# A change to a kernel

A Trainium2 kernel in raw Bass. Each change is traced through the code before it is run; then its result is given, and at the end why.

## The inputs

From the reference program:

~~~python
D_MODEL = 2048
BATCH = 1
SEQ = 512
DEPTH = 1
CHUNK = 64
N_PREV_CHUNKS = 8
BAND = N_PREV_CHUNKS + 1
REL_CLIP = 128
A_HEADS = 8
A_HEAD_DIM = 128
A_WIDTH = A_HEADS * A_HEAD_DIM
LRU_WIDTH = 512
LRU_BLOCKS = 8
LRU_BLOCK_DIM = LRU_WIDTH // LRU_BLOCKS
CONV_WIDTH = 4
LRU_C = 8.0
N_MEM = 256
C_HEADS = 4
C_HEAD_DIM = 128
C_WIDTH = C_HEADS * C_HEAD_DIM
MIX_WIDTH = A_WIDTH + LRU_WIDTH + C_WIDTH
IN_WIDTH = 3 * A_WIDTH + 2 * LRU_WIDTH + C_WIDTH
N_BRANCHES = 3
PEER_HEADS = 8
N_KEYS = 128
N_EXPERTS = N_KEYS * N_KEYS
PEER_QDIM = 256
PEER_HALF = PEER_QDIM // 2
PEER_TOPK = 16
TOK_BLOCK = 128
EPS = 1e-6
NEG = -1e30
kernel_name = "hybrid_chunk_attn_rglru_memxattn_peer"
~~~

The reference program's inputs, by name, type and shape:

~~~text
x: float32 [1, 512, 2048]
mem: float32 [1, 256, 2048]
norm1_g: float32 [2048]
w_in: float32 [2048, 4608]
attn_q_norm_g: float32 [128]
attn_k_norm_g: float32 [128]
rel_bias: float32 [8, 257]
conv_w: float32 [4, 512]
conv_b: float32 [512]
lru_wa: float32 [8, 64, 64]
lru_ba: float32 [512]
lru_wx: float32 [8, 64, 64]
lru_bx: float32 [512]
lru_lambda: float32 [512]
mem_norm_g: float32 [2048]
w_mem_kv: float32 [2048, 1024]
xq_norm_g: float32 [128]
xk_norm_g: float32 [128]
w_gate: float32 [2048, 6144]
b_gate: float32 [6144]
w_branch: float32 [2048, 2048]
w_o: float32 [2048, 2048]
norm2_g: float32 [2048]
w_peer_q: float32 [2048, 2048]
peer_keys: float32 [8, 2, 128, 128]
peer_u: float32 [16384, 2048]
peer_v: float32 [16384, 2048]
~~~

## The kernel

This version passes the check below. Parts that the changes do not touch are left out, as marked.

~~~python
from contextlib import ExitStack
import concourse.bass as bass
import numpy as np
from concourse import mybir
F32 = mybir.dt.float32
U32 = mybir.dt.uint32
F32R = mybir.dt.float32r
ALU = mybir.AluOpType
ACT = mybir.ActivationFunctionType
AX_X = mybir.AxisListType.X
P = 128
D = 2048
KC = D // P
S = 512
TT = S // P
MEM = 256
MT = MEM // P
CHUNK = 64
HA = 8
HC = 4
DH = 128
LC = 4
TAPS = 4
CLIP = 128
NREL = 2 * CLIP + 1
EXT = 3 * P
PH = 8
NKEYS = 128
TOPK = 16
JG = 8
NG = NKEYS // JG
ND = S - P
TG = TT - 1
TB = 32
NTB = ND // TB
HT = TB // 4
PAIRS = PH * TOPK
EPS = 1e-6
NEG = -1e30
LOWEST = -3.0e38
SCALE = float(DH) ** -0.5
SLOTS = 4
T_MK = 0
T_MV = T_MK + HC
T_QK = T_MV + 4
N_QK = 2 * HA + HC
T_LRU = T_QK + N_QK
T_V = T_LRU + 2 * LC
T_MIX = T_V + 8
T_WO = T_MIX + 4 * KC
T_PQ = T_WO + KC
S_LRU = T_LRU - T_QK
S_V = T_V - T_QK
S_MIX = T_MIX - T_QK
S_WO = S_MIX + 3 * KC
T_EXP = T_PQ + 2 * PH
class Steps:
    def __init__(self, eng, sem):
        self.eng, self.sem, self.start, self.n, self.turn, self.per = eng, sem, 0, 0, None, 0
    def loop(self, turn, per):
        self.start, self.n, self.turn, self.per = self.start + self.n, 0, turn, per
    def end(self, turns):
        assert self.n == self.per, (self.n, self.per)
        self.start, self.n, self.turn = self.start + turns * self.per, 0, None
    def did(self, ins):
        ins.then_inc(self.sem, 1)
        self.n += 1
        return self.n
    def wait(self, n=None):
        n = self.start + (self.n if n is None else n)
        self.eng.wait_ge(self.sem, n if self.turn is None else self.turn * self.per + n)
def hybrid_block(nc, x_t, mem_t, g1, g2, gmem, head_g, w_memk, w_memv, w_qk, w_lru_in, w_v, rel_rev,
                 lru_w, lru_vec, w_mix, b_gate, w_o, w_pq, keys, w_exp, u_rows, v_rows, out_t):
    ctx = ExitStack()
    with ctx:
        def sb(name, shape, dt=F32):
            return ctx.enter_context(nc.sbuf_tensor(name, shape, dt))
        def sem(name):
            return ctx.enter_context(nc.semaphore(name))
        ones = sb("ones", [P, P])
        ident = sb("ident", [P, P])
# ... lines 82 to 86 left out
        sp = sb("sp", [P, 6, LC])
        eps = sb("eps", [P, 1])
        rext = sb("rext", [HA, EXT])
        smax = sb("smax", [P, TT])
        nmax = sb("nmax", [P, TT])
        ssum = sb("ssum", [P, TT])
        rinv = sb("rinv", [P, TT])
        QM, KV, QC, GL, XL = 0, 4096, 12288, 14336, 16384
        MK, MV, TZ, Z = 18448, 19472, 20496, 22544
        base = -(-nc.sbuf_base // 64) * 64
        def place(name, kib, dims, dt=F32):
            return nc.alloc_sbuf_tensor_at(name, [P, *dims], dt, offset=base + int(kib * 1024))
# ... lines 99 to 126 left out
        def at(offset, *dims):
            n = int(np.prod(dims))
            v = arena[:, offset:offset + n]
            if len(dims) == 1:
                return v
            names = "abcd"[:len(dims)]
            return v.rearrange(f"p ({' '.join(names)}) -> p {' '.join(names)}", **dict(zip(names[1:], dims[1:])))
# ... lines 134 to 136 left out
        qT = at(QM, HA, S)
        kT = at(KV, HA, S)
        vA = at(KV + 4096, TT, HA * DH)
        qkc = at(QC, HC, S)
        gl = at(GL, LC, S)
        xl = at(XL, LC, S + TAPS - 1)
        mk = at(MK, HC, MEM)
        mv = at(MV, MT, HC * DH)
# ... lines 145 to 150 left out
        la = at(TZ + 1024, S)
        lr = at(TZ + 1536, S)
        tb = at(TZ, HA, 2 * P)
        s_sb = at(Z, TT, S)
        pT = [at(Z + 2048 + (0, 512, 896, 1152)[kt], (TT - kt) * P) for kt in range(TT)]
        pTc = [at(Z + 2048 + 512 * kt, S) for kt in range(MT)]
        qs = at(XL, S)
        vs = at(XL + 512, TT, DH)
        merged = at(KV, KC, S)
        sig = at(Z, 3, S)
        prod = at(Z + 1536, 3, S)
# ... lines 162 to 181 left out
        grec = at(MV + 64, TT * PH)
        routeT = at(XL, 3, ND)
        bank = [ctx.enter_context(nc.psum_tensor(f"bank{i}", [P, S], F32)) for i in range(8)]
        rel_dram = nc.dram_tensor("rel_ext", [P, HA, EXT], F32)
        table_dram = nc.dram_tensor("tables", [NTB, P, NKEYS * TB], F32).ap()
        slot_in = [sem(f"slot_in{i}") for i in range(SLOTS)]
        tile_done = sem("tile_done")
# ... lines 189 to 208 left out
            sem("rel_in"), sem("rel_filled"), sem("rel_out"), sem("bias_in"), sem("bias_ok"))
        class Attention:
            def __init__(self, n):
                self.staged = sem(f"{n}_staged")
                self.scores = sem(f"{n}_scores")
                self.taken = sem(f"{n}_taken")
                self.shifted = sem(f"{n}_shifted")
                self.exped = sem(f"{n}_exped")
                self.probs = sem(f"{n}_probs")
                self.turned = sem(f"{n}_turned")
                self.probsT = sem(f"{n}_probsT")
                self.mixed = sem(f"{n}_mixed")
                self.out = sem(f"{n}_out")
        at_a, at_c = Attention("band"), Attention("cross")
# ... lines 223 to 242 left out
        out_done = sem("out_done")
        wait_held, pool_held = sem("wait_held"), sem("pool_held")
        dve_step, pool_step = sem("dve_step"), sem("pool_step")
        def head_place(t, k):
            return arena[:, bass.ds((4 * t + k) * S + (t // 4) * (QC - 2 * HA * S), S)]
        def landed(eng, tile, turn=None, per=0):
            n = 16 * (tile // SLOTS + 1)
            eng.wait_ge(slot_in[tile % SLOTS], n if turn is None else turn * (16 * (per // SLOTS)) + n)
        block = ctx.enter_context(nc.Block())
        @block.sync
        def _(sync):
            def load(tile, src, turn=None, per=0):
                if tile >= SLOTS or turn is not None:
                    n = tile - SLOTS + 1
                    sync.wait_ge(tile_done, n if turn is None else turn * per + n)
                slot = ring[tile % SLOTS][:, :, :].rearrange("p a b -> p (a b)")
                sync.dma_start(slot, src).then_inc(slot_in[tile % SLOTS], 16)
            def row(w, n):
                return w[bass.ds(n, 1)].rearrange("a p n -> p (a n)")
            sync.dma_start(memT, mem_t).then_inc(mem_in, 16)
# ... lines 263 to 269 left out
            def load_half(slot, src):
                sync.dma_start(ring[slot][:, :, :].rearrange("p a b -> p (a b)"), src).then_inc(pair_in[slot], 16)
            for k in range(2):
                sync.wait_ge(tile_done, T_MV + k + 1)
                load_half(k, w_qk[k])
            def load_pairs(w, split, first, turns):
                with sync.Fori(0, turns) as t:
                    for k in range(2):
                        sync.wait_ge(quarter_lo, 8 * t + 4 * (split + k + 1))
                        load_half(k, row(w, 2 * t + first + k))
# ... lines 280 to 298 left out
            def load_raw(m, src):
                sync.wait_ge(split_lo, m - 1)
                sync.dma_start(ring[m_slot][:, :, :].rearrange("p a b -> p (a b)"), src).then_inc(raw_in[m_slot], 16)
# ... lines 302 to 327 left out
        def _(pool):
            nc.gpsimd.memset(ident[:, :], 0.0).then_inc(pool_step, 1)
            pool.iota(iota[:, :], [[1, P]], base=0, channel_multiplier=0,
                      allow_small_or_imprecise_dtypes=True).then_inc(const_made, 1)
            pool.wait_ge(pool_step, 1)
            pool.affine_select(out=ident[:, :], in_=ident[:, :], compare_op=ALU.not_equal, fill=1.0, base=0,
                               pattern=[[-1, P]], channel_multiplier=1).then_inc(const_made, 1)
            nc.gpsimd.memset(xl[:, :, 0:TAPS - 1], 0.0).then_inc(xl_zero, 1)
            nc.gpsimd.memset(lw, 0.0).then_inc(lw_zero, 1)
            def low_part(slot, number):
                for q in range(4):
                    part = slice(4 * q, 4 * q + 4)
                    pool.wait_ge(quarter_hi, 4 * number + q + 1)
                    nc.gpsimd.tensor_tensor(p_lo[:, part, :], ring[slot][:, part, :], p_hi[:, part, :].bitcast(F32),
                                            ALU.subtract).then_inc(quarter_lo, 1)
# ... lines 343 to 345 left out
            low_part(0, S_MIX)
            pool.wait_ge(lru_ok, LC)
            pool.wait_ge(head_ok, HC + N_QK)
            pool.wait_ge(v_copied, MT + 2 * TT)
            with pool.Fori(0, HA) as h:
                pool.wait_ge(at_a.mixed, h)
                nc.gpsimd.tensor_copy(qs, qT[:, bass.ds(h, 1), :].rearrange("p a s -> p (a s)")).then_inc(at_a.staged, 1)
                nc.gpsimd.tensor_copy(vs, vA[:, :, bass.ds(h * DH, DH)]).then_inc(at_a.staged, 1)
            with pool.Fori(0, HC) as h:
                pool.wait_ge(at_c.mixed, h)
                pool.wait_ge(at_a.mixed, HA)
                nc.gpsimd.tensor_copy(qs, qkc[:, bass.ds(h, 1), :].rearrange("p a s -> p (a s)")).then_inc(at_c.staged, 1)
                nc.gpsimd.tensor_copy(vs[:, 0:MT, :], mv[:, :, bass.ds(h * DH, DH)]).then_inc(at_c.staged, 1)
            with pool.Fori(0, KC) as c:
                for slot, k in ((1, 1), (0, 2), (0, 3)):
                    low_part(slot, 3 * c + S_MIX + k)
            pool.wait_ge(merged_ok, KC)
            nc.gpsimd.memset(sumsq, 0.0).then_inc(x2_sum, 1)
            def add_square(c):
                pool.wait_ge(x2_ok, c + 1)
                pool.wait_ge(x2_sum, c + 1)
                xk = xT[:, bass.ds(c, 1), :].rearrange("p a s -> p (a s)")
                nc.gpsimd.tensor_tensor(sqx, xk, xk, ALU.mult).then_inc(x2_sq, 1)
                pool.wait_ge(x2_sq, c + 1)
                nc.gpsimd.tensor_tensor(sumsq, sumsq, sqx, ALU.add).then_inc(x2_sum, 1)
            with pool.Fori(0, KC // 2 - 1) as t:
                for k in range(2):
# ... lines 373 to 377 left out
            with pool.Fori(0, PH) as t:
                for b in range(2):
                    pool.wait_ge(split_hi, 2 * t + b + 1)
                    nc.gpsimd.tensor_tensor(w_lo[b][:, :, :], ring[b][:, :, :], w_hi[b][:, :, :].bitcast(F32),
                                            ALU.subtract).then_inc(split_lo, 1)
            for number, rows in enumerate((u_rows, v_rows)):
                with pool.Fori(0, PAIRS // 2) as t:
                    for b in range(2):
                        pool.wait_ge(gath_free, 2 * t + b + 1 + number * PAIRS)
                        nc.gpsimd.tensor_copy(g_col[b][:, :], g_idx[:, bass.ds(2 * t + b, 1)]).then_inc(gath_col, 1)
                        pool.wait_ge(gath_col, 2 * t + b + 1 + number * PAIRS)
                        pool.sem_inc(pool_held, 1)
                        pool.indirect_dma_start(grow[b][:, :], None, rows, bass.IndirectOffsetOnAxis(g_col[b][:, :], 0)
                                                ).then_inc(gath_in[b], 16)
        @block.scalar
        def _(act_e):
            def f(out, in_, func=ACT.Copy, **kw):
                return nc.scalar.activation(out, in_, func, **kw)
# ... lines 396 to 412 left out
            def head_root(n, width, number):
                act_e.wait_ge(head_ss, number)
                f(rt[n % 2][:, 0:width], bank[4 + n % 2][:, 0:width], ACT.Sqrt, scale=1.0 / DH,
                  bias=eps[:, 0:1]).then_inc(head_rt, 1)
# ... lines 417 to 436 left out
            def high_part(slot, number, tiles, used, quarters=range(4)):
                act_e.wait_ge(pair_in[slot], 16 * tiles)
                for q in quarters:
                    if q < 3:
                        act_e.wait_ge(part_used, 3 * number + q - 2)
                    else:
                        act_e.wait_ge(tile_done, used)
                    part = slice(4 * q, 4 * q + 4)
                    f(p_hi[:, part, :], ring[slot][:, part, :]).then_inc(quarter_hi, 1)
# ... lines 446 to 462 left out
            def two_ahead(n):
                high_part(n % 2, n + 2 - T_QK, (n - T_QK) // 2 + 2, n + 2)
# ... lines 465 to 474 left out
            act_e.wait_ge(lam_abs, 1)
            f(sp[:, 1, :], sp[:, 0, :], ACT.Exp, scale=-1.0).then_inc(lam_exp, 1)
            for half in range(2):
                for n in range(3):
                    two_ahead(T_V + 4 * half + n)
                act_e.wait_ge(tile_done, T_V + 4 * half + 4)
                for m in range(TT):
                    f(vA[:, m, 512 * half:512 * half + 512], bank[4 * (1 - half) + m][:, :]).then_inc(v_copied, 1)
                if half == 0:
                    two_ahead(T_V + 3)
            act_e.wait_ge(conv_ok, LC)
            for side, dst in ((0, rg), (1, ig)):
                for k in range(LC):
                    act_e.wait_ge(lru_mm, LC * side + k + 1)
                    f(dst[:, k, :], bank[LC * side + k][:, :], ACT.Sigmoid,
                      bias=lvec[:, 5 + side, k:k + 1]).then_inc(lru_sig, 1)
            act_e.wait_ge(sp_ok, 1)
            act_e.wait_ge(lru_sig, LC)
            for k in range(LC):
                f(rg[:, k, :], rg[:, k, :], ACT.Tanh, scale=sp[:, 5, k:k + 1]).then_inc(lru_tanh, 1)
            for k in range(LC):
                act_e.wait_ge(lru_m2, k + 1)
                f(rg[:, k, :], rg[:, k, :], ACT.Sqrt).then_inc(lru_mult, 1)
            act_e.wait_ge(rel_filled, 1)
            act_e.dma_start(rel_dram.ap().rearrange("p h n -> h p n"),
                            rext[:, :].unsqueeze(1).to_broadcast([HA, P, EXT])).then_inc(rel_out, 16)
            act_e.wait_ge(rel_out, 16)
            act_e.wait_ge(lru_ok, LC)
            act_e.dma_start(tb, bass.AP(rel_dram, P - 1, [[HA * EXT - 1, P], [EXT, HA], [1, 2 * P]])).then_inc(bias_in, 16)
            def attention(a, turns, tiles, s_width, exp_in):
                with act_e.Fori(0, turns) as h:
                    for q in range(TT):
                        act_e.wait_ge(a.shifted, TT * h + q + 1)
                        w = s_width(q)
                        f(s_sb[:, q, 0:w], exp_in(q, w), ACT.Exp, bias=nmax[:, q:q + 1],
                          scale=1.0 if a is at_a else SCALE, accum_out=ssum[:, q:q + 1]).then_inc(a.exped, 1)
                    for kt in range(tiles):
                        act_e.wait_ge(a.turned, tiles * h + kt + 1)
                        act_e.wait_ge(a.mixed, h)
                        dst = pT[kt] if a is at_a else pTc[kt]
                        f(dst, bank[4 + kt][:, 0:dst.shape[-1]]).then_inc(a.probsT, 1)
            attention(at_a, HA, TT, lambda q: (q + 1) * P, lambda q, w: s_sb[:, q, 0:w])
            attention(at_c, HC, MT, lambda q: MEM, lambda q, w: bank[q][:, 0:w])
            with act_e.Fori(0, KC) as c:
                for b in range(3):
                    slot, tiles = ((1, 1), (0, 2), (0, 3))[b]
# ... lines 521 to 535 left out
            act_e.wait_ge(norm_ss, 3)
            f(rt2, bank[6][:, :], ACT.Sqrt, scale=1.0 / D, bias=eps[:, 0:1]).then_inc(norm_rt, 1)
            for c in range(KC):
                act_e.wait_ge(h2_made, c + 1)
                f(h_hi[:, c, :], h2[c % 2]).then_inc(h2_hi, 1)
            def high(n, b, free):
                act_e.wait_ge(raw_in[b], 16 * (n // 2) + 16)
                if free:
                    act_e.wait_ge(tile_done, n + T_PQ - 1)
                f(w_hi[b][:, :, :], ring[b][:, :, :]).then_inc(split_hi, 1)
# ... lines 546 to 548 left out
            def queries(t, last):
                for k in range(4):
                    act_e.wait_ge(tile_done, 4 * t + T_PQ + k + 1)
                    act_e.wait_ge(pq_scores, 4 * t)
                    f(qp[:, k, :], bank[k][:, :]).then_inc(pq_copied, 1)
                    if not (last and k >= 2):
                        high_in_turn(t, k)
                    act_e.wait_ge(pq_scores, 4 * t + k + 1)
                    act_e.wait_ge(sc_free, 4 * t + k + 1)
                    f(sc[:, k, :, :], bank[4 + k][:, :].rearrange("p (a b) -> p a b", a=TT)).then_inc(sc_copied, 1)
            def high_in_turn(t, k):
                b = k % 2
                act_e.wait_ge(raw_in[b], 32 * t + 16 * (k // 2 + 1) + 16)
                act_e.wait_ge(tile_done, 4 * t + T_PQ + k + 1)
                f(w_hi[b][:, :, :], ring[b][:, :, :]).then_inc(split_hi, 1)
# ... lines 564 to 586 left out
            def experts(g, last):
                for q in range(16):
                    act_e.wait_ge(tile_done, 16 * g + T_EXP + q + 1)
                    if q < JG:
                        act_e.wait_ge(act_ok, JG * g + max(q - 1, 0))
                        f(gel[q % 2][:, :], bank[q % 4][:, 0:ND], ACT.Gelu_apprx_tanh).then_inc(u_gelu, 1)
                    if not (last and q >= 14):
                        act_e.wait_ge(raw_in[q % 2], 128 * g + 16 * (PH + q // 2 + 1) + 16)
                        f(w_hi[q % 2][:, :, :], ring[q % 2][:, :, :]).then_inc(split_hi, 1)
# ... lines 596 to 603 left out
        def _(dve):
# ... lines 605 to 619 left out
            def head_norm(n, dst, width, gain, number):
                dve.wait_ge(head_rt, number)
                r = rt[n % 2][:, 0:width]
                st.did(v.reciprocal(r, r))
                st.wait()
                v.scalar_tensor_tensor(out=dst, in0=dst, scalar=gain, in1=r, op0=ALU.mult, op1=ALU.mult
                                       ).then_inc(head_ok, 1)
# ... lines 627 to 646 left out
            def step(ins):
                st.did(ins)
                st.wait()
# ... lines 650 to 692 left out
            dve.wait_ge(bias_in, 16)
            v.memset(tb[0:CHUNK, :, 2 * P - CHUNK:], NEG).then_inc(bias_ok, 1)
            dve.wait_ge(bias_ok, 1)
            def soften(a, h, q, w):
                dve.wait_ge(a.exped, TT * h + q + 1)
                st.did(v.reciprocal(rinv[:, q:q + 1], ssum[:, q:q + 1]))
                st.wait()
                v.tensor_scalar(s_sb[:, q, 0:w], s_sb[:, q, 0:w], rinv[:, q:q + 1], None, ALU.mult).then_inc(a.probs, 1)
            with dve.Fori(0, HA) as h:
                st.loop(h, 2 * TT + 2)
                dve.wait_ge(at_a.turned, TT * h)
                for q in range(TT):
                    dve.wait_ge(at_a.scores, TT * h + q + 1)
                    near = max(q - 1, 0) * P
                    w = (q + 1) * P
                    if near:
                        st.did(v.tensor_scalar(s_sb[:, q, 0:near], bank[q][:, 0:near], SCALE,
                                               tb[:, bass.ds(h, 1), 0:1].rearrange("p a b -> p (a b)"), ALU.mult, ALU.add))
                    v.scalar_tensor_tensor(
                        out=s_sb[:, q, near:w], in0=bank[q][:, near:w], scalar=SCALE,
                        in1=tb[:, bass.ds(h, 1), 2 * P - (w - near):].rearrange("p a b -> p (a b)"),
                        op0=ALU.mult, op1=ALU.add).then_inc(at_a.taken, 1)
                    st.wait()
                    dve.wait_ge(at_a.taken, TT * h + q + 1)
                    st.did(v.reduce_max(smax[:, q:q + 1], s_sb[:, q, 0:w], AX_X))
                    st.wait()
                    v.tensor_scalar(nmax[:, q:q + 1], smax[:, q:q + 1], -1.0, None, ALU.mult).then_inc(at_a.shifted, 1)
                    if q:
                        soften(at_a, h, q - 1, q * P)
                soften(at_a, h, TT - 1, S)
                dve.wait_ge(at_a.mixed, h + 1)
                dve.wait_ge(at_a.scores, TT * h + TT)
                v.tensor_scalar(qT[:, bass.ds(h, 1), :].rearrange("p a s -> p (a s)"), bank[0][:, :], 1.0, None,
                                ALU.mult).then_inc(at_a.out, 1)
                st.end(HA)
            with dve.Fori(0, HC) as h:
                st.loop(h, 2 * TT)
                dve.wait_ge(at_c.turned, MT * h)
                for q in range(TT):
                    dve.wait_ge(at_c.scores, TT * h + q + 1)
                    st.did(v.reduce_max(smax[:, q:q + 1], bank[q][:, 0:MEM], AX_X))
                    st.wait()
                    v.tensor_scalar(nmax[:, q:q + 1], smax[:, q:q + 1], -SCALE, None, ALU.mult).then_inc(at_c.shifted, 1)
                    if q:
                        soften(at_c, h, q - 1, MEM)
                soften(at_c, h, TT - 1, MEM)
                dve.wait_ge(at_c.mixed, h + 1)
                v.tensor_scalar(qkc[:, bass.ds(h, 1), :].rearrange("p a s -> p (a s)"), bank[0][:, :], 1.0, None,
                                ALU.mult).then_inc(at_c.out, 1)
                st.end(HC)
            with dve.Fori(0, KC) as c:
                st.loop(c, 1)
                dve.wait_ge(tile_done, 4 * c + T_MIX + 4)
# ... lines 746 to 749 left out
                st.did(v.tensor_tensor(prod[:, 0, :], prod[:, 0, :], prod[:, 1, :], ALU.add))
                st.wait()
                v.tensor_tensor(merged[:, bass.ds(c, 1), :].rearrange("p a s -> p (a s)"), prod[:, 0, :], prod[:, 2, :],
                                ALU.add).then_inc(merged_ok, 1)
# ... lines 754 to 776 left out
            dve.wait_ge(const_made, 4)
            v.tensor_copy(ident_r[:, :], ident[:, :]).then_inc(ident_ok, 1)
            dve.sem_inc(sc_free, 4)
            def best16(groups):
                def pause():
                    st.wait()
                    dve.sem_inc(wait_held, 1)
# ... lines 784 to 840 left out
            def one_hots(t, first):
                for q in range(4):
                    if not first or q >= 2:
                        dve.wait_ge(tab_mm, 8 * t + 2 * q - 2)
                    v.tensor_tensor(ohA[q % 2][:, :, :], iota[:, :].unsqueeze(1).to_broadcast([P, HT, P]),
                                    routeT[:, 0, bass.ds(TB * t + HT * q, HT)].unsqueeze(2).to_broadcast([P, HT, P]),
                                    ALU.is_equal).then_inc(oh_a, 1)
                    for n in range(HT):
                        tok = TB * t + HT * q + n
                        ins = v.tensor_scalar(ohB[q % 2][:, n, :], iota[:, :], routeT[:, 1, bass.ds(tok, 1)],
                                              routeT[:, 2, bass.ds(tok, 1)], ALU.is_equal, ALU.mult)
                    ins.then_inc(oh_b, 1)
# ... lines 853 to 855 left out
            def low(b, number):
                dve.wait_ge(split_hi, number)
                v.tensor_tensor(w_lo[b][:, :, :], ring[b][:, :, :], w_hi[b][:, :, :].bitcast(F32), ALU.subtract
                                ).then_inc(split_lo, 1)
# ... lines 860 to 862 left out
            def dot(g, q):
                dve.wait_ge(gath_in[q % 2], 128 * g + 16 * (q // 2) + 16)
                row = grow[q % 2][:, :].rearrange("p (a n) -> p a n", a=KC)
                v.scalar_tensor_tensor(out=row, in0=row, scalar=1.0, in1=h_tok, op0=ALU.mult, op1=ALU.mult,
                                       accum_out=g_dot[:, bass.ds(16 * g + q, 1)]).then_inc(gath_free, 1)
            def gather_add(g, q):
                dve.wait_ge(gath_in[q % 2], 128 * g + 16 * (q // 2) + 16)
                dve.wait_ge(gath_free, 16 * g + q + 2)
                row = grow[q % 2][:, :].rearrange("p (a n) -> p a n", a=KC)
                v.scalar_tensor_tensor(out=g_acc, in0=row, scalar=g_act[:, bass.ds(16 * g + q - PAIRS, 1)], in1=g_acc,
                                       op0=ALU.mult, op1=ALU.add).then_inc(gath_free, 1)
# ... lines 874 to 907 left out
        def _(pe):
            def mm(out, lhsT, rhs, start=True, stop=True):
                return nc.tensor.matmul(out, lhsT, rhs, start=start, stop=stop)
            def project(n, out, rhs, turn=None, per=0, ks=range(KC), inc=True):
                landed(pe, n, turn, per)
                for k in ks:
                    ins = mm(out, ring[n % SLOTS][:, k, :], rhs(k), start=(k == ks[0]), stop=(k == ks[-1]))
                if inc:
                    ins.then_inc(tile_done, 1)
            def head_sum(n, width, number):
                pe.wait_ge(head_sq, number)
                mm(bank[4 + n % 2][:, 0:width], ones[:, :], sq[n % 2][:, 0:width]).then_inc(head_ss, 1)
# ... lines 920 to 947 left out
            def split_mm(out, wh, wl, rh, rl, start, stop):
                mm(out, wh, rh, start=start, stop=False)
                mm(out, wh, rl, start=False, stop=False)
                return mm(out, wl, rh, start=False, stop=stop)
            def project_split(number, out, r_hi, r_lo, between=None):
                for q in range(4):
                    pe.wait_ge(quarter_lo, 4 * number + q + 1)
                    for c in range(4 * q, 4 * q + 4):
                        ins = split_mm(out, p_hi[:, c, :], p_lo[:, c, :], r_hi[:, c, :], r_lo[:, c, :], c == 0, c == KC - 1)
                    ins.then_inc(part_used if q < 3 else tile_done, 1)
                    if q == 0 and between is not None:
                        between()
# ... lines 960 to 962 left out
            def last_head(t, k):
                pe.wait_ge(head_rt, 4 * t + k + HC - 2)
                head_sum((k - 1) % 4, S, 4 * t + k + HC)
            def heads(t, first):
                for k in range(4):
                    if not first:
                        pe.wait_ge(head_sq, 4 * t + HC + k - 3)
                    project_split(4 * t + k, bank[k][:, :], norm_hi, norm_lo,
                                  None if first and k == 0 else lambda: last_head(t, k))
# ... lines 972 to 982 left out
            for half in range(2):
                if half:
                    pe.wait_ge(lin_copied, 2 * LC)
                for n in range(4):
                    wh, wl = (w[:, :, :].rearrange("p (c a) b -> p c (a b)", c=4) for w in (p_hi, p_lo))
                    for c in range(4):
                        pe.wait_ge(quarter_lo, 4 * (S_V + 4 * half + n) + c + 1)
                        for m in range(TT):
                            tok = slice(m * P, (m + 1) * P)
                            ins = split_mm(bank[4 * (1 - half) + m][:, :], norm_hi[:, 4 * n + c, tok], norm_lo[:, 4 * n + c, tok],
                                           wh[:, c, :], wl[:, c, :], n == 0 and c == 0, n == 3 and c == 3)
                        ins.then_inc(part_used if c < 3 else tile_done, 1)
            pe.wait_ge(lw_in, 64)
            pe.wait_ge(conv_ok, LC)
            pe.wait_ge(v_copied, MT + 2 * TT)
            for side in range(2):
                for k in range(LC):
                    mm(bank[LC * side + k][:, :], lw[:, side, k, :], xc[:, k, :]).then_inc(lru_mm, 1)
            pe.wait_ge(lru_sig, 2 * LC)
            with pe.Fori(0, HA) as h:
                pe.wait_ge(at_a.staged, 2 * h + 2)
                for q in range(TT):
                    pe.wait_ge(at_a.out, h)
                    mm(bank[q][:, 0:(q + 1) * P], qs[:, q * P:(q + 1) * P],
                       kT[:, bass.ds(h, 1), 0:(q + 1) * P].rearrange("p a s -> p (a s)")).then_inc(at_a.scores, 1)
                pe.wait_ge(at_a.probsT, TT * h)
                for q in range(TT):
                    pe.wait_ge(at_a.probs, TT * h + q + 1)
                    for kt in range(q + 1):
                        ins = nc.tensor.transpose(bank[4 + kt][:, (q - kt) * P:(q - kt + 1) * P],
                                                  s_sb[:, q, kt * P:(kt + 1) * P], ident[:, :])
                        if q == TT - 1:
                            ins.then_inc(at_a.turned, 1)
                for kt in range(TT):
                    pe.wait_ge(at_a.probsT, TT * h + kt + 1)
                    ins = mm(bank[0][:, kt * P:], vs[:, kt, :], pT[kt], start=(kt == 0), stop=(kt == TT - 1))
                ins.then_inc(at_a.mixed, 1)
            pe.wait_ge(at_a.out, HA)
            with pe.Fori(0, HC) as h:
                pe.wait_ge(at_c.staged, 2 * h + 2)
                pe.wait_ge(at_c.out, h)
                for q in range(TT):
                    mm(bank[q][:, 0:MEM], qs[:, q * P:(q + 1) * P],
                       mk[:, bass.ds(h, 1), :].rearrange("p a s -> p (a s)")).then_inc(at_c.scores, 1)
                pe.wait_ge(at_c.probsT, MT * h)
                for q in range(TT):
                    pe.wait_ge(at_c.probs, TT * h + q + 1)
                    for kt in range(MT):
                        ins = nc.tensor.transpose(bank[4 + kt][:, q * P:(q + 1) * P], s_sb[:, q, kt * P:(kt + 1) * P],
                                                  ident[:, :])
                        if q == TT - 1:
                            ins.then_inc(at_c.turned, 1)
                for kt in range(MT):
                    pe.wait_ge(at_c.probsT, MT * h + kt + 1)
                    ins = mm(bank[0][:, :], vs[:, kt, :], pTc[kt], start=(kt == 0), stop=(kt == MT - 1))
                ins.then_inc(at_c.mixed, 1)
            pe.wait_ge(at_c.out, HC)
            branch = ([qT[:, k, :] for k in range(HA)], [gl[:, k, :] for k in range(LC)], [qkc[:, k, :] for k in range(HC)])
            with pe.Fori(0, KC) as c:
# ... lines 1042 to 1057 left out
            pe.wait_ge(x2_sum, KC + 1)
            mm(bank[6][:, :], ones[:, :], sumsq).then_inc(norm_ss, 1)
            pe.wait_ge(keys_in, 16)
            def scores(n, k):
                pe.wait_ge(pq_copied, n + 1)
                for m in range(TT):
                    ins = mm(bank[4 + k][:, m * P:(m + 1) * P], qp[:, k, m * P:(m + 1) * P],
                             kys[:, bass.ds(n, 1), :].rearrange("p a n -> p (a n)"))
                ins.then_inc(pq_scores, 1)
# ... lines 1067 to 1099 left out
            def tables(t, first):
                for q in range(4):
                    pe.wait_ge(oh_a, 4 * t + q + 1)
                    pe.wait_ge(oh_b, 4 * t + q + 1)
                    for b in (2 * q, 2 * q + 1):
                        if not first:
                            pe.wait_ge(tab_copied, 8 * t + b - 7)
                        for n in range(4):
                            row = 4 * (b % 2) + n
                            ins = mm(bank[b][:, n * P:(n + 1) * P], ohA[q % 2][:, row, :], ohB[q % 2][:, row, :])
                        ins.then_inc(tab_mm, 1)
# ... lines 1111 to 1141 left out
def stationary(w):
    k, n = w.shape
    return np.ascontiguousarray(w.reshape(k // P, P, n // P, P).transpose(2, 1, 0, 3)).reshape(n // P, P, -1)
def moving(w):
    k, n = w.shape
    v = w.reshape(4, 4, P, n // 512, 512).transpose(3, 0, 2, 1, 4)
    return np.ascontiguousarray(v).reshape(-1, P, 2048)
def by_partition(vec):
    return np.ascontiguousarray(vec.reshape(-1, P).T)
# ... lines 1151 to 1157 left out
    mix = np.stack([*(stationary(a["w_gate"][:, b * D:(b + 1) * D]) for b in range(3)), stationary(a["w_branch"])], axis=1)
# ... lines 1159 to 1176 left out
def kernel(**inputs):
    import concourse.bacc as bacc
    from concourse.bass_utils import run_bass_kernel_spmd
    nc = bacc.Bacc("TRN2", target_bir_lowering=False, num_devices=1)
    arrays = {n: np.ascontiguousarray(v) for n, v in layout({n: np.asarray(v) for n, v in inputs.items()}).items()}
    args = [nc.dram_tensor(n, v.shape, mybir.dt.from_np(v.dtype), kind="ExternalInput").ap() for n, v in arrays.items()]
    out_t = nc.dram_tensor("out_t", (P, KC, S), F32, kind="ExternalOutput").ap()
    hybrid_block(nc, *args, out_t)
    r = run_bass_kernel_spmd(nc, [arrays], core_ids=[0])
    o = r.results[0]["out_t"]
    return np.ascontiguousarray(o.transpose(2, 1, 0).reshape(1, S, D))
~~~

## The check

Each version is built for the chip and then run in the instruction-level simulator with its race detector on. The run must end, and the outputs must be finite and agree with the reference within bounds. A version can fail by a data race, a semaphore race, a deadlock, NaN or inf, wrong values, a read of memory that it has not written, or a refusal by the build. The simulator fills memory that was never written with NaN and refuses most reads of bytes that still belong to an earlier tile.

## Change 1, to the kernel above

~~~diff
--- before.py
+++ after.py
@@ -87,10 +87,10 @@
         sp = sb("sp", [P, 6, LC])
         eps = sb("eps", [P, 1])
         rext = sb("rext", [HA, EXT])
-        smax = sb("smax", [P, TT])
-        nmax = sb("nmax", [P, TT])
-        ssum = sb("ssum", [P, TT])
-        rinv = sb("rinv", [P, TT])
+        smax = sb("smax", [P, 2, TT])
+        nmax = sb("nmax", [P, 2, TT])
+        ssum = sb("ssum", [P, 2, TT])
+        rinv = sb("rinv", [P, 2, TT])
         QM, KV, QC, GL, XL = 0, 4096, 12288, 14336, 16384
         MK, MV, TZ, Z = 18448, 19472, 20496, 22544
         base = -(-nc.sbuf_base // 64) * 64
@@ -151,11 +151,12 @@
         la = at(TZ + 1024, S)
         lr = at(TZ + 1536, S)
         tb = at(TZ, HA, 2 * P)
-        s_sb = at(Z, TT, S)
-        pT = [at(Z + 2048 + (0, 512, 896, 1152)[kt], (TT - kt) * P) for kt in range(TT)]
-        pTc = [at(Z + 2048 + 512 * kt, S) for kt in range(MT)]
-        qs = at(XL, S)
-        vs = at(XL + 512, TT, DH)
+        s_at = [P * q * (q + 1) // 2 for q in range(TT + 1)]
+        s_sb = [at(Z + s_at[TT] * e, s_at[TT]) for e in range(2)]
+        pT = [at(Z + 2 * s_at[TT] + (0, 512, 896, 1152)[kt], (TT - kt) * P) for kt in range(TT)]
+        pTc = [at(Z + 2 * s_at[TT] + 512 * kt, S) for kt in range(MT)]
+        qs = [at(XL + 512 * e, S) for e in range(2)]
+        vs = [at(XL + 1024 + 512 * e, TT, DH) for e in range(2)]
         merged = at(KV, KC, S)
         sig = at(Z, 3, S)
         prod = at(Z + 1536, 3, S)
@@ -182,6 +183,9 @@
         grec = at(MV + 64, TT * PH)
         routeT = at(XL, 3, ND)
         bank = [ctx.enter_context(nc.psum_tensor(f"bank{i}", [P, S], F32)) for i in range(8)]
+        s_ps = [bank[1][:, 3 * P:], bank[2][:, 0:2 * P], bank[1][:, 0:3 * P], bank[0][:, :]]
+        t_ps = [bank[4][:, :], bank[5][:, 0:3 * P], bank[6][:, 0:2 * P], bank[5][:, 3 * P:]]
+        c_ps = [[bank[2 * e + q // 2][:, (q % 2) * MEM:(q % 2 + 1) * MEM] for q in range(TT)] for e in range(2)]
         rel_dram = nc.dram_tensor("rel_ext", [P, HA, EXT], F32)
         table_dram = nc.dram_tensor("tables", [NTB, P, NKEYS * TB], F32).ap()
         slot_in = [sem(f"slot_in{i}") for i in range(SLOTS)]
@@ -209,7 +213,8 @@
             sem("rel_in"), sem("rel_filled"), sem("rel_out"), sem("bias_in"), sem("bias_ok"))
         class Attention:
             def __init__(self, n):
-                self.staged = sem(f"{n}_staged")
+                self.staged_q = sem(f"{n}_staged_q")
+                self.staged_v = sem(f"{n}_staged_v")
                 self.scores = sem(f"{n}_scores")
                 self.taken = sem(f"{n}_taken")
                 self.shifted = sem(f"{n}_shifted")
@@ -243,8 +248,20 @@
         out_done = sem("out_done")
         wait_held, pool_held = sem("wait_held"), sem("pool_held")
         dve_step, pool_step = sem("dve_step"), sem("pool_step")
+        def band_s(e, q):
+            return s_sb[e][:, s_at[q]:s_at[q + 1]]
+        def cross_s(e, q):
+            return s_sb[e][:, MEM * q:MEM * (q + 1)]
         def head_place(t, k):
             return arena[:, bass.ds((4 * t + k) * S + (t // 4) * (QC - 2 * HA * S), S)]
+        def in_pairs(eng, heads, start, step):
+            for e in range(2):
+                start(e, e)
+            with eng.Fori(0, heads // 2 - 1) as t:
+                for e in range(2):
+                    step(2 * t + e, e, True)
+            for e in range(2):
+                step(heads - 2 + e, e, False)
         def landed(eng, tile, turn=None, per=0):
             n = 16 * (tile // SLOTS + 1)
             eng.wait_ge(slot_in[tile % SLOTS], n if turn is None else turn * (16 * (per // SLOTS)) + n)
@@ -347,15 +364,23 @@
             pool.wait_ge(lru_ok, LC)
             pool.wait_ge(head_ok, HC + N_QK)
             pool.wait_ge(v_copied, MT + 2 * TT)
-            with pool.Fori(0, HA) as h:
-                pool.wait_ge(at_a.mixed, h)
-                nc.gpsimd.tensor_copy(qs, qT[:, bass.ds(h, 1), :].rearrange("p a s -> p (a s)")).then_inc(at_a.staged, 1)
-                nc.gpsimd.tensor_copy(vs, vA[:, :, bass.ds(h * DH, DH)]).then_inc(at_a.staged, 1)
-            with pool.Fori(0, HC) as h:
-                pool.wait_ge(at_c.mixed, h)
-                pool.wait_ge(at_a.mixed, HA)
-                nc.gpsimd.tensor_copy(qs, qkc[:, bass.ds(h, 1), :].rearrange("p a s -> p (a s)")).then_inc(at_c.staged, 1)
-                nc.gpsimd.tensor_copy(vs[:, 0:MT, :], mv[:, :, bass.ds(h * DH, DH)]).then_inc(at_c.staged, 1)
+            def stage(a, heads, q_of, v_of, v_tiles):
+                def q_stage(h, e):
+                    nc.gpsimd.tensor_copy(qs[e], q_of[:, bass.ds(h, 1), :].rearrange("p a s -> p (a s)")).then_inc(a.staged_q, 1)
+                def v_stage(h, e):
+                    nc.gpsimd.tensor_copy(vs[e][:, 0:v_tiles, :], v_of[:, :, bass.ds(h * DH, DH)]).then_inc(a.staged_v, 1)
+                for e in range(2):
+                    q_stage(e, e)
+                    v_stage(e, e)
+                with pool.Fori(0, heads // 2 - 1) as t:
+                    for e in range(2):
+                        pool.wait_ge(a.scores, TT * (2 * t + e + 1))
+                        q_stage(2 * t + e + 2, e)
+                        pool.wait_ge(a.mixed, 2 * t + e + 1)
+                        v_stage(2 * t + e + 2, e)
+            stage(at_a, HA, qT, vA, TT)
+            pool.wait_ge(at_a.mixed, HA)
+            stage(at_c, HC, qkc, mv, MT)
             with pool.Fori(0, KC) as c:
                 for slot, k in ((1, 1), (0, 2), (0, 3)):
                     low_part(slot, 3 * c + S_MIX + k)
@@ -501,20 +526,22 @@
             act_e.wait_ge(rel_out, 16)
             act_e.wait_ge(lru_ok, LC)
             act_e.dma_start(tb, bass.AP(rel_dram, P - 1, [[HA * EXT - 1, P], [EXT, HA], [1, 2 * P]])).then_inc(bias_in, 16)
-            def attention(a, turns, tiles, s_width, exp_in):
-                with act_e.Fori(0, turns) as h:
+            def attention(a, heads, tiles, s_of, exp_in, turned_ps, dst, scale):
+                def exps(h, e):
                     for q in range(TT):
                         act_e.wait_ge(a.shifted, TT * h + q + 1)
-                        w = s_width(q)
-                        f(s_sb[:, q, 0:w], exp_in(q, w), ACT.Exp, bias=nmax[:, q:q + 1],
-                          scale=1.0 if a is at_a else SCALE, accum_out=ssum[:, q:q + 1]).then_inc(a.exped, 1)
+                        f(s_of(e, q), exp_in(e, q), ACT.Exp, bias=nmax[:, e, q:q + 1], scale=scale,
+                          accum_out=ssum[:, e, q:q + 1]).then_inc(a.exped, 1)
+                def copies(h, e, more):
+                    act_e.wait_ge(a.mixed, h)
                     for kt in range(tiles):
                         act_e.wait_ge(a.turned, tiles * h + kt + 1)
-                        act_e.wait_ge(a.mixed, h)
-                        dst = pT[kt] if a is at_a else pTc[kt]
-                        f(dst, bank[4 + kt][:, 0:dst.shape[-1]]).then_inc(a.probsT, 1)
-            attention(at_a, HA, TT, lambda q: (q + 1) * P, lambda q, w: s_sb[:, q, 0:w])
-            attention(at_c, HC, MT, lambda q: MEM, lambda q, w: bank[q][:, 0:w])
+                        f(dst[kt], turned_ps[kt]).then_inc(a.probsT, 1)
+                    if more:
+                        exps(h + 2, e)
+                in_pairs(act_e, heads, exps, copies)
+            attention(at_a, HA, TT, band_s, band_s, t_ps, pT, 1.0)
+            attention(at_c, HC, MT, cross_s, lambda e, q: c_ps[e][q], [bank[4][:, :], bank[5][:, :]], pTc, SCALE)
             with act_e.Fori(0, KC) as c:
                 for b in range(3):
                     slot, tiles = ((1, 1), (0, 2), (0, 3))[b]
@@ -693,53 +720,56 @@
             dve.wait_ge(bias_in, 16)
             v.memset(tb[0:CHUNK, :, 2 * P - CHUNK:], NEG).then_inc(bias_ok, 1)
             dve.wait_ge(bias_ok, 1)
-            def soften(a, h, q, w):
-                dve.wait_ge(a.exped, TT * h + q + 1)
-                st.did(v.reciprocal(rinv[:, q:q + 1], ssum[:, q:q + 1]))
-                st.wait()
-                v.tensor_scalar(s_sb[:, q, 0:w], s_sb[:, q, 0:w], rinv[:, q:q + 1], None, ALU.mult).then_inc(a.probs, 1)
-            with dve.Fori(0, HA) as h:
-                st.loop(h, 2 * TT + 2)
-                dve.wait_ge(at_a.turned, TT * h)
+            def attention(a, heads, scores, s_of, dst, steps):
+                def step(h, e, more):
+                    for q in range(TT):
+                        dve.wait_ge(a.exped, TT * h + q + 1)
+                        st.did(v.reciprocal(rinv[:, e, q:q + 1], ssum[:, e, q:q + 1]))
+                        st.wait()
+                        v.tensor_scalar(s_of(e, q), s_of(e, q), rinv[:, e, q:q + 1], None, ALU.mult).then_inc(a.probs, 1)
+                    if more:
+                        scores(h + 2, e)
+                    dve.wait_ge(a.mixed, h + 1)
+                    v.tensor_scalar(dst[:, bass.ds(h, 1), :].rearrange("p a s -> p (a s)"), bank[7][:, :], 1.0, None,
+                                    ALU.mult).then_inc(a.out, 1)
+                for e in range(2):
+                    scores(e, e)
+                with dve.Fori(0, heads // 2 - 1) as t:
+                    st.loop(t, 2 * (steps + TT))
+                    for e in range(2):
+                        step(2 * t + e, e, True)
+                    st.end(heads // 2 - 1)
+                for e in range(2):
+                    step(heads - 2 + e, e, False)
+            def band_scores(h, e):
+                if not isinstance(h, int):
+                    dve.wait_ge(at_a.turned, TT * (h - 1))
                 for q in range(TT):
                     dve.wait_ge(at_a.scores, TT * h + q + 1)
                     near = max(q - 1, 0) * P
                     w = (q + 1) * P
+                    row = band_s(e, q)
                     if near:
-                        st.did(v.tensor_scalar(s_sb[:, q, 0:near], bank[q][:, 0:near], SCALE,
+                        st.did(v.tensor_scalar(row[:, 0:near], s_ps[q][:, 0:near], SCALE,
                                                tb[:, bass.ds(h, 1), 0:1].rearrange("p a b -> p (a b)"), ALU.mult, ALU.add))
                     v.scalar_tensor_tensor(
-                        out=s_sb[:, q, near:w], in0=bank[q][:, near:w], scalar=SCALE,
+                        out=row[:, near:w], in0=s_ps[q][:, near:w], scalar=SCALE,
                         in1=tb[:, bass.ds(h, 1), 2 * P - (w - near):].rearrange("p a b -> p (a b)"),
                         op0=ALU.mult, op1=ALU.add).then_inc(at_a.taken, 1)
+                    if near:
+                        st.wait()
+                    dve.wait_ge(at_a.taken, TT * h + q + 1)
+                    st.did(v.reduce_max(smax[:, e, q:q + 1], row, AX_X))
                     st.wait()
-                    dve.wait_ge(at_a.taken, TT * h + q + 1)
-                    st.did(v.reduce_max(smax[:, q:q + 1], s_sb[:, q, 0:w], AX_X))
-                    st.wait()
-                    v.tensor_scalar(nmax[:, q:q + 1], smax[:, q:q + 1], -1.0, None, ALU.mult).then_inc(at_a.shifted, 1)
-                    if q:
-                        soften(at_a, h, q - 1, q * P)
-                soften(at_a, h, TT - 1, S)
-                dve.wait_ge(at_a.mixed, h + 1)
-                dve.wait_ge(at_a.scores, TT * h + TT)
-                v.tensor_scalar(qT[:, bass.ds(h, 1), :].rearrange("p a s -> p (a s)"), bank[0][:, :], 1.0, None,
-                                ALU.mult).then_inc(at_a.out, 1)
-                st.end(HA)
-            with dve.Fori(0, HC) as h:
-                st.loop(h, 2 * TT)
-                dve.wait_ge(at_c.turned, MT * h)
+                    v.tensor_scalar(nmax[:, e, q:q + 1], smax[:, e, q:q + 1], -1.0, None, ALU.mult).then_inc(at_a.shifted, 1)
+            def cross_scores(h, e):
                 for q in range(TT):
                     dve.wait_ge(at_c.scores, TT * h + q + 1)
-                    st.did(v.reduce_max(smax[:, q:q + 1], bank[q][:, 0:MEM], AX_X))
+                    st.did(v.reduce_max(smax[:, e, q:q + 1], c_ps[e][q], AX_X))
                     st.wait()
-                    v.tensor_scalar(nmax[:, q:q + 1], smax[:, q:q + 1], -SCALE, None, ALU.mult).then_inc(at_c.shifted, 1)
-                    if q:
-                        soften(at_c, h, q - 1, MEM)
-                soften(at_c, h, TT - 1, MEM)
-                dve.wait_ge(at_c.mixed, h + 1)
-                v.tensor_scalar(qkc[:, bass.ds(h, 1), :].rearrange("p a s -> p (a s)"), bank[0][:, :], 1.0, None,
-                                ALU.mult).then_inc(at_c.out, 1)
-                st.end(HC)
+                    v.tensor_scalar(nmax[:, e, q:q + 1], smax[:, e, q:q + 1], -SCALE, None, ALU.mult).then_inc(at_c.shifted, 1)
+            attention(at_a, HA, band_scores, band_s, qT, TT + 2)
+            attention(at_c, HC, cross_scores, cross_s, qkc, TT)
             with dve.Fori(0, KC) as c:
                 st.loop(c, 1)
                 dve.wait_ge(tile_done, 4 * c + T_MIX + 4)
@@ -999,43 +1029,49 @@
                 for k in range(LC):
                     mm(bank[LC * side + k][:, :], lw[:, side, k, :], xc[:, k, :]).then_inc(lru_mm, 1)
             pe.wait_ge(lru_sig, 2 * LC)
-            with pe.Fori(0, HA) as h:
-                pe.wait_ge(at_a.staged, 2 * h + 2)
+            def band_scores(h, e):
+                pe.wait_ge(at_a.staged_q, h + 1)
+                pe.wait_ge(at_a.taken, TT * h)
                 for q in range(TT):
-                    pe.wait_ge(at_a.out, h)
-                    mm(bank[q][:, 0:(q + 1) * P], qs[:, q * P:(q + 1) * P],
+                    mm(s_ps[q], qs[e][:, q * P:(q + 1) * P],
                        kT[:, bass.ds(h, 1), 0:(q + 1) * P].rearrange("p a s -> p (a s)")).then_inc(at_a.scores, 1)
-                pe.wait_ge(at_a.probsT, TT * h)
+            def cross_scores(h, e):
+                pe.wait_ge(at_c.staged_q, h + 1)
                 for q in range(TT):
-                    pe.wait_ge(at_a.probs, TT * h + q + 1)
-                    for kt in range(q + 1):
-                        ins = nc.tensor.transpose(bank[4 + kt][:, (q - kt) * P:(q - kt + 1) * P],
-                                                  s_sb[:, q, kt * P:(kt + 1) * P], ident[:, :])
-                        if q == TT - 1:
-                            ins.then_inc(at_a.turned, 1)
-                for kt in range(TT):
-                    pe.wait_ge(at_a.probsT, TT * h + kt + 1)
-                    ins = mm(bank[0][:, kt * P:], vs[:, kt, :], pT[kt], start=(kt == 0), stop=(kt == TT - 1))
-                ins.then_inc(at_a.mixed, 1)
+                    mm(c_ps[e][q], qs[e][:, q * P:(q + 1) * P],
+                       mk[:, bass.ds(h, 1), :].rearrange("p a s -> p (a s)")).then_inc(at_c.scores, 1)
+            def attention(a, heads, scores, turn, tiles, mix):
+                def step(h, e, more):
+                    pe.wait_ge(a.probsT, tiles * h)
+                    for q in range(TT):
+                        pe.wait_ge(a.probs, TT * h + q + 1)
+                        turn(e, q)
+                    if more:
+                        scores(h + 2, e)
+                    pe.wait_ge(a.staged_v, h + 1)
+                    pe.wait_ge(a.out, h)
+                    for kt in range(tiles):
+                        pe.wait_ge(a.probsT, tiles * h + kt + 1)
+                        ins = mix(e, kt)
+                    ins.then_inc(a.mixed, 1)
+                in_pairs(pe, heads, scores, step)
+            def band_turn(e, q):
+                for kt in range(q + 1):
+                    ins = nc.tensor.transpose(t_ps[kt][:, (q - kt) * P:(q - kt + 1) * P],
+                                              band_s(e, q)[:, kt * P:(kt + 1) * P], ident[:, :])
+                    if q == TT - 1:
+                        ins.then_inc(at_a.turned, 1)
+            def cross_turn(e, q):
+                for kt in range(MT):
+                    ins = nc.tensor.transpose(bank[4 + kt][:, q * P:(q + 1) * P], cross_s(e, q)[:, kt * P:(kt + 1) * P],
+                                              ident[:, :])
+                    if q == TT - 1:
+                        ins.then_inc(at_c.turned, 1)
+            attention(at_a, HA, band_scores, band_turn, TT,
+                      lambda e, kt: mm(bank[7][:, kt * P:], vs[e][:, kt, :], pT[kt], start=(kt == 0), stop=(kt == TT - 1)))
             pe.wait_ge(at_a.out, HA)
-            with pe.Fori(0, HC) as h:
-                pe.wait_ge(at_c.staged, 2 * h + 2)
-                pe.wait_ge(at_c.out, h)
-                for q in range(TT):
-                    mm(bank[q][:, 0:MEM], qs[:, q * P:(q + 1) * P],
-                       mk[:, bass.ds(h, 1), :].rearrange("p a s -> p (a s)")).then_inc(at_c.scores, 1)
-                pe.wait_ge(at_c.probsT, MT * h)
-                for q in range(TT):
-                    pe.wait_ge(at_c.probs, TT * h + q + 1)
-                    for kt in range(MT):
-                        ins = nc.tensor.transpose(bank[4 + kt][:, q * P:(q + 1) * P], s_sb[:, q, kt * P:(kt + 1) * P],
-                                                  ident[:, :])
-                        if q == TT - 1:
-                            ins.then_inc(at_c.turned, 1)
-                for kt in range(MT):
-                    pe.wait_ge(at_c.probsT, MT * h + kt + 1)
-                    ins = mm(bank[0][:, :], vs[:, kt, :], pTc[kt], start=(kt == 0), stop=(kt == MT - 1))
-                ins.then_inc(at_c.mixed, 1)
+            attention(at_c, HC, cross_scores, cross_turn, MT,
+                      lambda e, kt: mm(bank[7][:, :], vs[e][:, kt, :], pTc[kt], start=(kt == 0), stop=(kt == MT - 1)))
             pe.wait_ge(at_c.out, HC)
             branch = ([qT[:, k, :] for k in range(HA)], [gl[:, k, :] for k in range(LC)], [qkc[:, k, :] for k in range(HC)])
             with pe.Fori(0, KC) as c:
~~~

### Trace

1. Hunks in diff order.
 - `smax`, `nmax`, `ssum`, `rinv` gain a parity dimension.
 - `s_sb` becomes two packed arrays; `pT`/`pTc` move to Z+2560; `qs`, `vs` are doubled inside XL.
 - New PSUM views: `s_ps` (banks 0-2), `t_ps` (banks 4-6), `c_ps` (banks 0-3). Bank 7 takes the mix.
 - `staged` splits into `staged_q` and `staged_v`. Helpers `band_s`, `cross_s`, `in_pairs` are added.
 - Pool stages two heads ahead.
 - ACT does `exps` for heads 0 and 1, then `copies(h)` followed by `exps(h+2)`.
 - DVE softens head h, scores head h+2, then evacuates bank 7.
 - PE turns, scores two heads ahead, then mixes.

2. Sizes. `s_at` = [0,128,384,768,1280]. The two `s_sb` arrays cover Z to Z+2560. `pT` offsets 0, 512, 896, 1152 plus 128 end at Z+3840, and `pTc` ends at Z+3584. The old end was Z+3328, so 512 more floats of the arena are used. The arena's size and its other tenants are in left-out lines, so that stays unsettled. `cross_s` ends at 1024, under 1280. `qs` and `vs` end at XL+2048 = 18432, below MK = 18448. The statistics grow by 64 bytes per partition in all.

3. Shapes. `s_ps` widths are 128, 256, 384, 512, matching (q+1)*P. `t_ps` widths are 512, 384, 256, 128, matching the `pT` widths. For kt=1, q=3 the slice is 256:384, inside `bank[5][:, 0:3 * P]`. The mix writes bank 7 from kt*P, with start only at kt=0 covering all 512 columns. Each score matmul is a single start/stop group, so bits cleared by a bank neighbour break no partial sum.

4. Does the DVE step counter balance? Band scores do 1+1+2+2 = 6 = TT+2, and softening does 4. One trip of two heads makes 20 = 2*(6+4). Cross: 2*(4+4) = 16, and the code makes 16. The first two scores run outside the loop and are absorbed by `self.start + self.n` in `loop`. `end(heads // 2 - 1)` adds 3 or 1 trips. The tail steps count with `turn` None, and the next `st.loop` absorbs them. Balanced.

5. Does the order of the band close without a cycle? PE: scores(0), scores(1) after `taken` 4. Step 0 waits `probs` 1..4, turns, then scores(2) after `staged_q` 3 and `taken` 8. DVE has both heads taken before softening, and Pool stages q(2) once `scores` is 4. ACT's copies(0) need `turned` 1..4, then `exps(2)` need `shifted` 9..12; DVE scores(2) needs `turned` 4 and `scores` 12, both made before PE's mix(0). DVE then waits `mixed` 1, which PE gives after `probsT` 4. Last trip, h=4: PE scores(6) need `staged_q` 7, for which Pool needs `mixed` 4, given by mix(3) in the previous step, and `scores` 20. Tail: step(6) and step(7) score nothing. Pool's last v_stage(7) waits `mixed` 6, given by mix(5). No cycle.

6. Are the doubled SBUF buffers protected? `s_sb[e]` for head h is rewritten after `turned` TT*(h-1), which covers head h-2. In the cross part ACT writes it after copies(h) waited for both `turned` increments. `qs[e]` is rewritten after `scores` TT*(h+1), and `vs[e]` after `mixed` h+1. `pT` is rewritten after `mixed` h. `nmax[:, e]` is rewritten after DVE has waited for all `exped` of head h. `ssum` is rewritten only after `shifted` of head h+2, which follows the reciprocals' `st.wait()`. Cross staging waits `mixed` HA. Each is closed by its wait.

7. The removed `if near: st.wait()` case: at q=0,1 no counted instruction precedes `reduce_max`, and `taken` orders the row. In-place softening follows `exped`. The evacuation into `qT[h]` follows `mixed`, hence the Pool's read of `qT[h]`. No bytes are exposed.

8. Bytes of PSUM. Band scores of head h wait `taken` TT*h, so all previous reads are over. Transposes wait `probsT` tiles*h. Bank 7 waits `out` h. Cross scores for h+2 follow `probs` of head h, so DVE's maximum and ACT's Exp on `c_ps[e]` are over. No byte is touched unordered.

9. Banks of PSUM are a separate question: the old code gave each q its own bank. Now `s_ps[0]` is `bank[1][:, 3 * P:]` and `s_ps[2]` is `bank[1][:, 0:3 * P]`. PE's loop issues q=0 (increment `scores`), q=1 on bank 2, q=2 on bank 1, q=3 on bank 0, with no wait in the q loop. DVE passes `at_a.scores, TT * h + q + 1` at q=0 and reads bank 1 columns 384:512. Nothing orders that read against PE's q=2 write into bank 1 on all the same partitions. The Trainium skill's PSUM page states that two engines on one bank and quadrant at once collide even at disjoint columns, and that guarding must go by bank, not address.

10. Does any other line happen to order them? For head 2, DVE waits `turned` 4 and then `scores` 9; PE gives both before its q=2 matmul. `taken` 8 concerns heads 0 and 1 only. The pair stays unordered.

11. The transposes repeat it. At q=3, kt=1 ends on bank 5 and raises `turned` to 4h+2; ACT then copies `t_ps[1]`, bank 5 columns 0:384. PE continues with kt=2 on bank 6 and kt=3 on `t_ps[3]` = `bank[5][:, 3 * P:]`. ACT's wait for kt=1 is `tiles * h + 2`, not 4h+4. ACT reads bank 5 while PE may write it. ACT's preceding copy of bank 4 may delay it, but that is timing, not a wait.

12. Cross part: `c_ps[e][0]` and `c_ps[e][1]` share bank 2e. PE writes q=1 directly after q=0 while DVE may take q=0's maximum. ACT's Exp on q=0 (after `shifted`) may also meet DVE's maximum on q=1 in the same bank; the same page counts reads against reads as collisions.

13. Weighing. Counts, waits, shapes and visible buffer placement hold, with the arena end unseen. What remains is bank sharing between engines without an ordering wait, first met in band scores on bank 1, then in bank 5, then in cross banks 0-3. If the check looked only at bytes, the version would get through; since a bank conflict counts as a data race, the forecast is a race on a PSUM bank.

Verdict before the run: it fails with a data race (chance of passing: 36 in 100).

### Result

The version failed with a data race.

~~~text
PsumBankConflict: PSUM bank conflict (core 0): DVE READ(bank1) and the earlier PE WRITE(bank1) both use PSUM bank 1, partitions 0-31, and nothing orders them: the earlier instruction is PE instruction #1891 and engine DVE is only synchronized with PE instructions through #1889.
Prior Instruction I-6694 :  PE Matmult out=[dt.float32@bank1_set:[[512, 128], [1, 384]]] in=[dt.float32@arena_55_set+4096:[[26640, 128], [1, 384]], dt.float32@arena_55_set+16640:[[26640, 128], [1, 128]]] start_tensor_calc=True stop_tensor_calc=True tile_size=(128, 128) tile_position=(0, 0)  update:S[band_scores]++1
Current Instruction I-2730 : DVE TensorScalarPtr wait:S[band_scores]>=1 out=[dt.float32@arena_55_set+22544:[[26640, 128], [1, 128]]] in=[dt.float32@bank1_set+384:[[512, 128], [1, 128]], 0.08838834764831845, dt.float32@arena_55_set+20624:[[26640, 128], [1, 128]]] op0=AluOpType.mult reverse0=False op1=AluOpType.add reverse1=False apply_transpose=False is_tensor_scalar_addr=False is_scalar_tensor_tensor=True is_tensor_tensor_scan=False negate_second_output=False  update:S[band_taken]++1
~~~

## Trying a fix

Step 9 found it: DVE's head-0 q=0 read of `bank1` columns 384:512 meets PE #1891, q=2's write of columns 0:384; DVE knows only #1889. Unused bank 3 separates them. Steps 11 and 12 name the siblings, which need waits covering every access sharing a bank.

~~~diff
--- before.py
+++ after.py
@@ -184,5 +184,5 @@
         routeT = at(XL, 3, ND)
         bank = [ctx.enter_context(nc.psum_tensor(f"bank{i}", [P, S], F32)) for i in range(8)]
-        s_ps = [bank[1][:, 3 * P:], bank[2][:, 0:2 * P], bank[1][:, 0:3 * P], bank[0][:, :]]
+        s_ps = [bank[3][:, 0:P], bank[2][:, 0:2 * P], bank[1][:, 0:3 * P], bank[0][:, :]]
         t_ps = [bank[4][:, :], bank[5][:, 0:3 * P], bank[6][:, 0:2 * P], bank[5][:, 3 * P:]]
         c_ps = [[bank[2 * e + q // 2][:, (q % 2) * MEM:(q % 2 + 1) * MEM] for q in range(TT)] for e in range(2)]
@@ -530,5 +530,5 @@
                 def exps(h, e):
                     for q in range(TT):
-                        act_e.wait_ge(a.shifted, TT * h + q + 1)
+                        act_e.wait_ge(a.shifted, TT * h + (q if a is at_a else q | 1) + 1)
                         f(s_of(e, q), exp_in(e, q), ACT.Exp, bias=nmax[:, e, q:q + 1], scale=scale,
                           accum_out=ssum[:, e, q:q + 1]).then_inc(a.exped, 1)
@@ -536,5 +536,5 @@
                     act_e.wait_ge(a.mixed, h)
                     for kt in range(tiles):
-                        act_e.wait_ge(a.turned, tiles * h + kt + 1)
+                        act_e.wait_ge(a.turned, tiles * h + (tiles if kt else 1))
                         f(dst[kt], turned_ps[kt]).then_inc(a.probsT, 1)
                     if more:
@@ -765,5 +765,5 @@
             def cross_scores(h, e):
                 for q in range(TT):
-                    dve.wait_ge(at_c.scores, TT * h + q + 1)
+                    dve.wait_ge(at_c.scores, TT * h + (q | 1) + 1)
                     st.did(v.reduce_max(smax[:, e, q:q + 1], c_ps[e][q], AX_X))
                     st.wait()
~~~

Band scores now sit on four separate banks. ACT reads bank 5 only after all transposes; cross maxima follow both writes of their bank, and cross Exps follow both maxima. No increment count changes, and each awaited increment comes before its producer depends on the waiter, so no cycle arises. Bank 3 is free until the cross part, which waits for `out`. The arena row of 26640 floats holds the end at Z+3840; an unseen tenant or later conflict remains the risk. Chance of passing: 85 in 100.

The patched version passed the check.

The run confirms that the reported bank 1 race is gone and that the patched version passes; it was not run on a chip. The patch cures the fault. The added waits for bank 5 and the cross banks were never tested alone. They give up ACT's copy of `t_ps[1]` beside the last transposes and early cross maxima and Exps. Alternatively, with the other added waits kept, DVE's q=0 could wait for `at_a.scores` at `TT * h + 3`; no run tried that.

## Why change 1 failed

The rule comes from the Trainium skill's PSUM page: two engines on one bank and quadrant need an order, even at disjoint columns.

The original loop repeated `pe.wait_ge(at_a.out, h)` for every q, with the same value each time, so it did not order one q against the next either. There `bank[q]` gave each q its own bank, and `at_a.out` held back the next head.

A chip would be harmed when the accesses overlap: the page measures an error status and wrong data or dropped writes. Not run here.

The trace in hindsight. Step 9 decided it.

Step 2 left the arena's end open. The message's row length of 26640 settles it: the highest new address, Z + 3840 = 26384, fits. Whether another buffer lives in the added 512 columns rests on left-out lines; the patched version keeps that layout and passed the simulator.

The second faults of steps 11 and 12 (bank 5 between ACT and PE, cross banks among PE, DVE and ACT) were not reported, since the run stopped earlier. The patched version has neither: ACT waits for `tiles` when kt is above 0, and in the cross part DVE waits for both writes of a shared bank and ACT for both of its maxima.

To carry over. When a change packs several PSUM regions into one bank, list for each bank every engine's reads and writes and demand an order between any two accesses by different engines that share a 32-partition quadrant, even where the columns are disjoint; a semaphore for the first region does not order a later matmul into the second.
